# A change to a kernel

A Trainium2 kernel in raw Bass. Each change is traced through the code before it is run; then its result is given, and at the end why.

## The inputs

From the reference program:

~~~python
D_MODEL = 1024
BATCH = 1
SEQ = 1024
DEPTH = 1
DEC_BATCH = 8
DEC_SEQ = 4
PAST_LEN = 1024
PAGE_SIZE = 128
A_HEADS = 8
A_HD = 64
A_QK = 2 * A_HD
A_DV = 2 * A_HD
ROPE_THETA = 10000.0
Q_BLOCK = 128
B_HEADS = 8
B_DK = 128
B_DV = 128
CONV_W = 4
DN_CHUNK = 64
D_FF = 2816
NORM_EPS = 1e-6
A_Q_WIDTH = A_HEADS * A_QK
A_V_WIDTH = A_HEADS * A_DV
B_K_WIDTH = B_HEADS * B_DK
B_V_WIDTH = B_HEADS * B_DV
CONV_CH = 2 * B_K_WIDTH + B_V_WIDTH
IN_SPLITS = (A_Q_WIDTH, A_Q_WIDTH, A_V_WIDTH, CONV_CH, B_V_WIDTH, B_HEADS, B_HEADS, D_MODEL, D_MODEL)
D_IN = sum(IN_SPLITS)
kernel_name = "hybrid_diffattn_gdn_macaron_step"
~~~

The reference program's inputs, by name, type and shape:

~~~text
x_prompt: float32 [1, 1024, 1024]
x_sample: float32 [8, 4, 1024]
cache_k: float32 [1, 80, 128, 8, 128]
cache_v: float32 [1, 80, 128, 8, 128]
state_conv: float32 [1, 8, 3, 3072]
state_delta: float32 [1, 8, 8, 128, 128]
page_table: int32 [8, 8]
ffn1_pre_norm: float32 [1, 1024]
ffn1_w_in: float32 [1, 1024, 5632]
ffn1_w_out: float32 [1, 2816, 1024]
ffn1_post_norm: float32 [1, 1024]
mix_pre_norm: float32 [1, 1024]
w_in: float32 [1, 1024, 9232]
conv_w: float32 [1, 4, 3072]
lambda_q1: float32 [1, 64]
lambda_k1: float32 [1, 64]
lambda_q2: float32 [1, 64]
lambda_k2: float32 [1, 64]
attn_subln: float32 [1, 128]
a_log: float32 [1, 8]
dt_bias: float32 [1, 8]
delta_norm: float32 [1, 128]
w_a_out: float32 [1, 1024, 1024]
w_b_out: float32 [1, 1024, 1024]
w_o: float32 [1, 1024, 1024]
mix_post_norm: float32 [1, 1024]
ffn2_pre_norm: float32 [1, 1024]
ffn2_w_in: float32 [1, 1024, 5632]
ffn2_w_out: float32 [1, 2816, 1024]
ffn2_post_norm: float32 [1, 1024]
~~~

## The kernel

This version passes the check below. Parts that the changes do not touch are left out, as marked.

~~~python
from contextlib import ExitStack
import numpy as np
import concourse.bass as bass
from concourse import mybir
ALU = mybir.AluOpType
ACT = mybir.ActivationFunctionType
F32 = mybir.dt.float32
F32R = mybir.dt.float32r
I32 = mybir.dt.int32
AX = mybir.AxisListType
P = 128
D = 1024
KT = D // P
# ... lines 14 to 16 left out
T = LP + NS
TT = LP // P
CH = T // 3
# ... lines 20 to 27 left out
EPS = 1e-6
# ... lines 29 to 31 left out
OFF_QKVB, OFF_Z, OFF_AB, OFF_GATE = 3072, 6144, 7168, 7184
# ... lines 33 to 39 left out
C_ONE = C_LEV + LEVELS * P
C_MEAN = C_ONE + P
# ... lines 42 to 46 left out
C_SAME = C_MNEW + NB * NS
C_EPS = C_SAME + NS
# ... lines 49 to 85 left out
def cols(c):
    return slice(c * CH, (c + 1) * CH)
def wait(eng, s, value):
    if not (isinstance(value, int) and value <= 0):
        eng.wait_ge(s, value)
def semaphores(nc, ctx, prefix):
    made = []
    def make(name):
        made.append(nc.alloc_semaphore(name=prefix + name))
        return made[-1]
    def give_back():
        nc.clear_and_free_semaphores(made)
        nc.all_engine_barrier()
    ctx.callback(give_back)
    return make
def load_tokens(nc, m, x_prompt, x_sample):
    with ExitStack() as ctx:
        sem = semaphores(nc, ctx, "")
        const_in, turned, moved = sem("ld_const_in"), sem("ld_turned"), sem("ld_moved")
        row_in = [sem("ld_row_in0"), sem("ld_row_in1")]
        rows = ctx.enter_context(nc.sbuf_tensor("rows", [P, 2, D], F32))
        block = ctx.enter_context(nc.Block())
# ... lines 108 to 110 left out
        def _(sp):
            sp.dma_start(m.cst[:, :], m.d_const).then_inc(const_in, 16)
            for k in range(2):
                sp.dma_start(rows[:, k, :], xp[k]).then_inc(row_in[k], 16)
            with sp.Fori(1, TT // 2) as i:
                for k in range(2):
                    sp.wait_ge(turned, 2 * i + k - 1)
                    sp.dma_start(rows[:, k, :], xp[bass.ds(2 * i + k, 1)].rearrange("o p d -> (o p) d")).then_inc(row_in[k], 16)
            sp.wait_ge(turned, TT - 1)
            sp.dma_start(rows[0:NS, 0, :], x_sample.rearrange("b l d -> (b l) d")).then_inc(row_in[0], 16)
        @block.tensor
        def _(pe):
            pe.wait_ge(const_in, 16)
            def turn(k, n):
                for f in range(KT):
                    mm = nc.tensor.transpose(m.ps[:, 2 * k + f // 4, (f % 4) * P:(f % 4) * P + n],
                                             rows[0:n, k, f * P:(f + 1) * P], ident[0:n, 0:n])
                mm.then_inc(turned, 1)
            with pe.Fori(0, TT // 2) as i:
                for k in range(2):
                    pe.wait_ge(row_in[k], 16 * i + 16)
                    pe.wait_ge(moved, 2 * i + k)
                    turn(k, P)
            pe.wait_ge(row_in[0], 16 * (TT // 2) + 16)
            pe.wait_ge(moved, TT)
            turn(0, NS)
        @block.vector
        def _(dve):
            nc.vector.memset(m.warm[:, :], 0.0).then_inc(moved, 1)
            with dve.Fori(0, TT // 2) as i:
                for k in range(2):
                    dve.wait_ge(turned, 2 * i + k + 1)
                    nc.vector.tensor_copy(m.resid[:, :, bass.ds((2 * i + k) * P, P)],
                                          m.ps[:, 2 * k:2 * k + 2, :].rearrange("p b (f t) -> p (b f) t", t=P)).then_inc(moved, 1)
            dve.wait_ge(turned, TT + 1)
            nc.vector.tensor_copy(m.resid[:, :, LP:T],
                                  m.ps[:, 0:2, :].rearrange("p b (f t) -> p (b f) t", t=P)[:, :, 0:NS]).then_inc(moved, 1)
def small_params(nc, m, gains, subln, dnorm, lams, a_log, dt_bias, state_conv, conv_w):
    with ExitStack() as ctx:
        sem = semaphores(nc, ctx, "")
# ... lines 151 to 153 left out
        grow = ctx.enter_context(nc.sbuf_tensor("grow", [P, P], F32))
        lrow = ctx.enter_context(nc.sbuf_tensor("lrow", [1, 8, HD], F32))
        crow = ctx.enter_context(nc.sbuf_tensor("crow", [P, CONV_CH], F32))
        block = ctx.enter_context(nc.Block())
        NR = NB * (CW - 1)
        ident = m.cst[:, C_ID:C_ID + P]
        CT = CONV_CH // P
        @block.sync
        def _(sp):
            for n, g in enumerate(gains):
                sp.dma_start(grow[n * KT:(n + 1) * KT, :], g.rearrange("o (f p) -> (o f) p", p=P)).then_inc(par_in, 16)
            sp.dma_start(grow[6 * KT:6 * KT + 1, :], subln).then_inc(par_in, 16)
            sp.dma_start(grow[6 * KT + 1:NG, :], dnorm).then_inc(par_in, 16)
            for n, l in enumerate(lams):
                sp.dma_start(lrow[0:1, n, :], l).then_inc(par_in, 16)
            sp.dma_start(crow[0:NR, :], state_conv.rearrange("o b w c -> (o b w) c")).then_inc(par_in, 16)
            sp.dma_start(crow[NR:NR + CW, :], conv_w.rearrange("o w c -> (o w) c")).then_inc(par_in, 16)
            sp.dma_start(m.alog[0:H, 0:1], a_log.rearrange("o h -> h o")).then_inc(par_in, 16)
            sp.dma_start(m.alog[0:H, 1:2], dt_bias.rearrange("o h -> h o")).then_inc(par_in, 16)
        @block.tensor
        def _(pe):
            pe.wait_ge(par_in, 16 * 16)
            nc.tensor.transpose(m.ps[:, 0, 0:NG], grow[0:NG, :], ident[0:NG, 0:NG]).then_inc(turned, 1)
            for j in range(CT):
                mm = nc.tensor.transpose(m.ps[:, 1 + j // 12, (j % 12) * 32:(j % 12) * 32 + NR + CW],
                                         crow[0:NR + CW, j * P:(j + 1) * P], ident[0:NR + CW, 0:NR + CW])
            mm.then_inc(turned, 1)
            pe.wait_ge(lam_f, 1)
            nc.tensor.matmul(m.ps[:, 3, 0:1], m.cst[0:1, C_ONE:C_ONE + P], lrow[0:1, 7, 2:3],
                             start=True, stop=True).then_inc(turned, 1)
        @block.vector
        def _(dve):
            dve.wait_ge(turned, 1)
            nc.vector.tensor_copy(m.gain[:, :], m.ps[:, 0, 0:NG]).then_inc(copied, 1)
# ... lines 188 to 195 left out
            nc.vector.tensor_reduce(lrow[0:1, 6, 0:2], lrow[0:1, 4:6, :], AX.X, ALU.add).then_inc(lam_s, 1)
            dve.wait_ge(lam_e, 1)
            nc.vector.scalar_tensor_tensor(out=lrow[0:1, 7, 2:3], in0=lrow[0:1, 7, 0:1], scalar=LAM_INIT,
                                           in1=lrow[0:1, 7, 1:2], op0=ALU.add, op1=ALU.subtract).then_inc(lam_f, 1)
            dve.wait_ge(turned, 3)
            nc.vector.tensor_copy(m.lam[:, 0:1], m.ps[:, 3, 0:1]).then_inc(copied, 1)
            dve.wait_ge(copied, 6)
            nc.vector.tensor_scalar(m.lam[:, 1:2], m.lam[:, 0:1], -1.0, None, ALU.mult).then_inc(copied, 1)
            dve.wait_ge(copied, 7)
            nc.vector.scalar_tensor_tensor(out=m.comb[:, :], in0=m.cst[:, C_MINUS:C_MINUS + 16], scalar=m.lam[:, 1:2],
                                           in1=m.cst[:, C_POS:C_POS + 16], op0=ALU.mult, op1=ALU.add).then_inc(copied, 1)
        @block.scalar
        def _(act):
            act.wait_ge(lam_s, 3)
# ... lines 210 to 273 stand in the diff
        w_in_full = [sem("raw_full0"), sem("raw_full1")]
        hi_done, lo_done, up_mm, down_mm = (sem(n) for n in ("w_hi", "w_lo", "up_mm", "down_mm"))
        silu_done, h_done, h_hi, h_split, down_added = (sem(n) for n in ("silu", "h", "h_hi", "h_split", "down_added"))
        hid_hi = ctx.enter_context(nc.sbuf_tensor(name + "hid_hi", [P, 2, 2, T], F32R))
        hid_lo = ctx.enter_context(nc.sbuf_tensor(name + "hid_lo", [P, 2, 2, T], F32R))
        silu = ctx.enter_context(nc.sbuf_tensor(name + "silu", [P, T], F32))
        hid = ctx.enter_context(nc.sbuf_tensor(name + "hid", [P, T], F32))
        block = ctx.enter_context(nc.Block())
        win = w_in.rearrange("o (f p) n -> p (o f) n", p=P)
# ... lines 283 to 288 left out
        def schedule(eng, up, down):
# ... lines 290 to 292 left out
            with eng.Fori(1, BLK // 2) as i:
# ... lines 294 to 301 left out
        def _(sp):
            def load(unit, k, src, first):
                if not first:
                    sp.wait_ge(lo_done, unit - 1)
                sp.dma_start(m.w_raw[:, k, :].rearrange("p (a n) -> p a n", n=src.shape[-1]), src).then_inc(w_in_full[k], 16)
            def up(b, par, unit, peeled):
                for t in range(2):
                    for g in range(2):
                        load(unit + 2 * t + g, g, win[:, :, bass.ds(g * FF + (2 * b + t) * P, P)],
                             peeled and par == 0 and t == 0)
            def down(b, par, unit, peeled):
                for g in range(2):
                    load(unit + g, g, wout[:, bass.ds(b, 1), :, g * 512:(g + 1) * 512].rearrange("p o t n -> p (o t) n"), False)
            schedule(sp, up, down)
        @block.scalar
        def _(act):
            def high(unit, k):
                act.wait_ge(w_in_full[k], 8 * (unit - k) + 16)
                nc.scalar.copy(m.w_hi[:, k, :], m.w_raw[:, k, :]).then_inc(hi_done, 1)
            def up(b, par, unit, peeled):
                for t in range(2):
                    for g in range(2):
                        act.wait_ge(up_mm, 12 * b + 6 * t + 3 * g + 3)
                        high(unit + 2 * t + g + 2, g)
                        if g == 0:
                            for c in range(3):
                                if not (peeled and par == 0 and t == 0):
                                    act.wait_ge(h_done, 6 * b + 3 * t + c - 2)
                                nc.scalar.activation(silu[:, cols(c)], m.ps[:, c, 0:CH], ACT.Silu).then_inc(silu_done, 1)
                        else:
                            if not peeled and t == 0:
                                act.wait_ge(down_mm, 24 * b - 24)
                            for c in range(3):
                                act.wait_ge(h_done, 6 * b + 3 * t + c + 1)
                                nc.scalar.copy(hid_hi[:, par, t, cols(c)], hid[:, cols(c)]).then_inc(h_hi, 1)
            def down(b, par, unit, peeled):
                for g in range(2):
# ... lines 339 to 341 left out
                    high(unit + g + 2, g)
            high(0, 0)
            high(1, 1)
            schedule(act, up, down)
        @block.vector
        def _(dve):
            def low(unit, k):
                dve.wait_ge(hi_done, unit + 1)
                nc.vector.tensor_tensor(m.w_lo[:, k, :], m.w_raw[:, k, :], m.w_hi[:, k, :].bitcast(F32),
                                        ALU.subtract).then_inc(lo_done, 1)
            def up(b, par, unit, peeled):
                for t in range(2):
                    first = peeled and par == 0 and t == 0
                    low(unit + 2 * t + 2, 0)
                    low(unit + 2 * t + 3, 1)
                    for c in range(3):
# ... lines 358 to 361 left out
                        nc.vector.tensor_tensor(hid[:, cols(c)], silu[:, cols(c)], m.ps[:, 3 + c, 0:CH], ALU.mult).then_inc(h_done, 1)
            def down(b, par, unit, peeled):
                for o in range(KT):
                    for c in range(3):
                        dve.wait_ge(down_mm, 24 * b + 3 * o + c + 1)
                        bank = 3 * (o % 2) + c
                        if peeled:
                            nc.vector.tensor_copy(m.acc[:, o, cols(c)], m.ps[:, bank, 0:CH]).then_inc(down_added, 1)
                        else:
                            dve.wait_ge(down_added, 24 * b + 3 * o + c - 23)
                            nc.vector.tensor_tensor(m.acc[:, o, cols(c)], m.acc[:, o, cols(c)], m.ps[:, bank, 0:CH],
                                                    ALU.add).then_inc(down_added, 1)
# ... lines 374 to 379 left out
        def _(pool):
            def up(b, par, unit, peeled):
                for t in range(2):
                    for c in range(3):
                        pool.wait_ge(h_hi, 6 * b + 3 * t + c + 1)
                        nc.gpsimd.tensor_tensor(hid_lo[:, par, t, cols(c)], hid[:, cols(c)],
                                                hid_hi[:, par, t, cols(c)].bitcast(F32), ALU.subtract).then_inc(h_split, 1)
            def down(b, par, unit, peeled):
                pass
            schedule(pool, up, down)
        @block.tensor
        def _(pe):
            def up(b, par, unit, peeled):
                for t in range(2):
                    for g in range(2):
                        pe.wait_ge(lo_done, unit + 2 * t + g + 1)
# ... lines 396 to 408 left out
            def down(b, par, unit, peeled):
                pe.wait_ge(h_split, 6 * b + 6)
                for o in range(KT):
                    g = o // 4
                    if o % 4 == 0:
                        pe.wait_ge(lo_done, unit + g + 1)
# ... lines 415 to 428 left out
def store_tokens(nc, m, y_prompt, y_sample):
    with ExitStack() as ctx:
        sem = semaphores(nc, ctx, "")
        turned, moved = sem("st_turned"), sem("st_moved")
        stored = [sem("st_stored0"), sem("st_stored1")]
        rows = ctx.enter_context(nc.sbuf_tensor("out_rows", [P, 2, D], F32))
        block = ctx.enter_context(nc.Block())
        yp = y_prompt.rearrange("o (t p) d -> (o t) p d", p=P)
        @block.tensor
        def _(pe):
            for i in range(TT + 1):
                n = P if i < TT else NS
                if i >= 2:
                    pe.wait_ge(moved, i - 1)
                for f in range(KT):
                    mm = nc.tensor.transpose(m.ps[0:n, 2 * (i % 2) + f // 4, (f % 4) * P:(f % 4 + 1) * P],
                                             m.resid[:, f, i * P:i * P + n], m.cst[:, C_ID:C_ID + P])
                mm.then_inc(turned, 1)
        @block.vector
        def _(dve):
            for i in range(TT + 1):
                n = P if i < TT else NS
                dve.wait_ge(turned, i + 1)
                if i >= 2:
                    dve.wait_ge(stored[i % 2], 16 * (i // 2))
                k = i % 2
                nc.vector.tensor_copy(rows[0:n, k, :].rearrange("p (b f) -> p b f", b=2), m.ps[0:n, 2 * k:2 * k + 2, :]).then_inc(moved, 1)
        @block.sync
        def _(sp):
            for i in range(TT + 1):
                sp.wait_ge(moved, i + 1)
                if i < TT:
                    sp.dma_start(yp[i], rows[:, i % 2, :]).then_inc(stored[i % 2], 16)
                else:
                    sp.dma_start(y_sample.rearrange("b l d -> (b l) d"), rows[0:NS, 0, :]).then_inc(stored[0], 16)
            sp.wait_ge(stored[0], 16 * 5)
            sp.wait_ge(stored[1], 16 * 4)
def attention_heads(nc, m, w_in, o_dram, k_prompt, v_prompt, k_sample, v_sample):
# ... lines 467 to 481 left out
    by_dve = {f: n - by_act[f] for f, n in order.items()}
    NA = sum(f[0] in ("value", "key_rows") for f in fills)
    ND = NF - NA
    with ExitStack() as ctx:
        sem = semaphores(nc, ctx, "at_")
        sb = lambda n, s, d=F32: ctx.enter_context(nc.sbuf_tensor("at_" + n, s, d))
        raw_full = [sem("raw_full0"), sem("raw_full1")]
        (hi_done, lo_done, proj_mm, scores_mm, filled, moved_act, moved_dve) = (
            sem(n) for n in ("w_hi", "w_lo", "proj_mm", "scores", "filled", "moved_act", "moved_dve"))
# ... lines 491 to 494 left out
        (scaled, out_ln, out_rstd, out_normed, k_out, o_out) = (
            sem(n) for n in ("scaled", "out_ln", "out_rstd", "out_normed", "k_out", "o_out"))
# ... lines 497 to 517 left out
        block = ctx.enter_context(nc.Block())
# ... lines 519 to 532 left out
        def _(sp):
            sp.dma_start(rope[:, :], m.d_rope).then_inc(rope_in, 16)
            def loads(h, par):
                for u in range(3):
                    k = unit_parity(par, u)
                    if not (isinstance(h, int) and h == 0 and u < 2):
                        sp.wait_ge(lo_done, 3 * h + u - 1)
                    sp.dma_start(m.w_raw[:, k, :].rearrange("p (f n) -> p f n", n=P),
                                 win[:, :, bass.ds(u * D + h * P, P)]).then_inc(raw_full[k], 16)
            schedule(sp, lambda h: loads(h, 0), lambda h, par, more: loads(h + 1, 1 - par) if more else None)
# ... lines 543 to 547 left out
        def _(act):
            def high(h, par, u):
                n, k, full = split_args(h, par, u)
                act.wait_ge(raw_full[k], full)
                nc.scalar.copy(m.w_hi[:, k, :], m.w_raw[:, k, :]).then_inc(hi_done, 1)
            def take(h, par, g, last):
                u, c, bank = g // 3, g % 3, (par + g) % 2
                act.wait_ge(proj_mm, G * h + g + 1)
                if u < 2:
# ... lines 557 to 560 left out
                    for q in range(4):
                        dst = rotx[32 * q:32 * q + 32, g % 2, :]
                        src = m.ps[32 * (q ^ 1):32 * (q ^ 1) + 32, bank, 0:CH]
# ... lines 564 to 589 left out
            def head(h, par, more):
                fb, ab = NF * h + 6, NA * h + 3
                def value(i):
# ... lines 593 to 597 left out
                    nc.scalar.activation(o_rows[:, i, :], m.ps[:, 6 + order[f] % 2, 0:P], ACT.Copy,
                                         scale=inv[:, i % 2, 0:1]).then_inc(moved_act, 1)
# ... lines 600 to 625 left out
        def _(dve):
            def low(h, par, u):
                n, k, _ = split_args(h, par, u)
                dve.wait_ge(hi_done, n + 1)
                nc.vector.tensor_tensor(m.w_lo[:, k, :], m.w_raw[:, k, :], m.w_hi[:, k, :].bitcast(F32),
                                        ALU.subtract).then_inc(lo_done, 1)
# ... lines 632 to 757 left out
        def _(pe):
# ... lines 759 to 788 left out
            def rows(h, par):
                first = isinstance(h, int) and h == 0
                bf, ba, bd = (NF * (h - 1) + 6, NA * (h - 1) + 3, ND * (h - 1) + 3) if not first else (0, 0, 0)
                for kind in ("key_rows", "value_rows"):
                    for n in range(3):
# ... lines 794 to 802 left out
                        src = qk[:, par, 1, :] if kind == "key_rows" else v_raw[:, :]
# ... lines 804 to 861 left out
def attention_sample(nc, m, cache_k, cache_v, page_table, o_dram):
# ... lines 863 to 866 left out
    with ExitStack() as ctx:
        sem = semaphores(nc, ctx, "sa_")
        sb = lambda n, s, d=F32: ctx.enter_context(nc.sbuf_tensor("sa_" + n, s, d))
# ... lines 870 to 875 left out
        sq_done, summed, ln_done, rs_done, normed, gained = (sem(n) for n in ("sq", "summed", "ln", "rs", "normed", "gained"))
# ... lines 877 to 894 left out
        block = ctx.enter_context(nc.Block())
# ... lines 896 to 933 left out
        def _(act):
            def step(b, g):
                n = 2 * b + g
                new, combining, _, _, _ = stages(b, g)
                if new:
# ... lines 939 to 943 left out
                    nc.scalar.activation(pr[:, g, 0:PAST], m.ps[:, 4:6, :].rearrange("p b k -> p (b k)"), ACT.Exp,
                                         bias=nmax[:, g:g + 1], accum_out=den[:, 0:1]).then_inc(exp_done, 1)
# ... lines 946 to 957 left out
        def _(pool):
            nc.gpsimd.memset(qz[:, :, :, :], 0.0).then_inc(q_zero, 1)
# ... lines 960 to 1075 left out
NT = TT + 1
K_G, K_GC, K_EGC, K_EKD, K_BETA, K_BEGC, K_EGT, K_EGTS = range(8)
NCOL = 8
def delta_gates(nc, m, w_in):
    with ExitStack() as ctx:
        sem = semaphores(nc, ctx, "dg_")
        sb = lambda n, s, d=F32: ctx.enter_context(nc.sbuf_tensor("dg_" + n, s, d))
        raw_full, hi_done, lo_done, prod = (sem(n) for n in ("raw_full", "hi", "lo", "prod"))
        shifted, negabs, exp_neg, logged, soft, g_done, beta_done = (
            sem(n) for n in ("shifted", "negabs", "exp_neg", "logged", "soft", "g", "beta"))
        turned, moved, seq_done, summed, zeroed, part, exped, b_done = (
            sem(n) for n in ("turned", "moved", "seq", "summed", "zeroed", "part", "exped", "b"))
        raw = sb("raw", [P, KT, 16])
        hi = sb("hi", [P, KT, 16], F32R)
        lo = sb("lo", [P, KT, 16], F32R)
        x = sb("x", [H, T])
        na = sb("na", [H, T])
        lg = sb("lg", [H, T])
# ... lines 1094 to 1098 left out
        tmp = sb("tmp", [P, NT, H])
        block = ctx.enter_context(nc.Block())
# ... lines 1101 to 1104 left out
        def _(sp):
            sp.dma_start(raw[:, :, :], w_in.rearrange("o (f p) n -> p (o f) n", p=P)[:, :, OFF_AB:OFF_AB + 16]).then_inc(raw_full, 16)
# ... lines 1107 to 1185 left out
def delta_heads(nc, m, w_in, o_dram, state, conv_prompt, conv_sample, delta_prompt, delta_sample):
    with ExitStack() as ctx:
        sem = semaphores(nc, ctx, "dl_")
        sb = lambda n, s, d=F32: ctx.enter_context(nc.sbuf_tensor("dl_" + n, s, d))
        raw_full = [sem("raw_full0"), sem("raw_full1")]
        hi_done, lo_done, proj_mm, taken = (sem(n) for n in ("w_hi", "w_lo", "proj_mm", "taken"))
        padded, conv_done, silu_done, tail_done, tail_mm, tail_moved, tail_out = (
            sem(n) for n in ("padded", "conv", "silu", "tail", "tail_mm", "tail_moved", "tail_out"))
        tok_mm, tok_moved, squared, sum_sq, ln_done, rs_done, rs_q, normed = (
# ... lines 1195 to 1233 left out
        block = ctx.enter_context(nc.Block())
# ... lines 1235 to 1247 left out
        def tile(t):
            return (P, slice(t * P, (t + 1) * P)) if t < TT else (NS, slice(0, NS))
# ... lines 1250 to 1266 left out
        def _(act):
            def high(n, k):
                act.wait_ge(raw_full[k], 8 * (n - k) + 16)
                nc.scalar.copy(m.w_hi[:, k, :], m.w_raw[:, k, :]).then_inc(hi_done, 1)
# ... lines 1271 to 1297 left out
            def head(h, more):
# ... lines 1299 to 1306 left out
                sq = bt[:, :, 0:2, :]
# ... lines 1308 to 1376 left out
        def _(dve):
            def low(n, k):
                dve.wait_ge(hi_done, n + 1)
                nc.vector.tensor_tensor(m.w_lo[:, k, :], m.w_raw[:, k, :], m.w_hi[:, k, :].bitcast(F32), ALU.subtract).then_inc(lo_done, 1)
# ... lines 1381 to 1506 left out
        def _(pool):
# ... lines 1508 to 1511 left out
            def head(h, more):
# ... lines 1513 to 1542 left out
                nc.gpsimd.tensor_tensor(km[:, :, :], kd[0:NS, TT:TT + 1, :].to_broadcast([NS, NB, P]),
                                                m.cst[0:NS, C_SEQ:C_SEQ + NB].rearrange("p (b o) -> p b o", o=1).to_broadcast([NS, NB, P]), ALU.mult).then_inc(km_done, 1)
                pool.wait_ge(tail_moved, h + 1)
                for n, (dst, a, b) in enumerate(((conv_prompt, 0, 3), (conv_sample, 3, 27))):
                    rows = dst.rearrange("o b w (k h d) -> (o b w) k h d", k=3, d=P)
                    pool.dma_start(rows[:, :, bass.ds(h, 1), :].rearrange("r k o d -> r k (o d)"), tails[a:b, :, :]).then_inc(tail_out, 16)
                pool.wait_ge(z_done, 3 * h + 3)
                pool.dma_start(o_dram[bass.ds(h, 1)].rearrange("o p t -> (o p) t"), zs[:, :]).then_inc(out_done, 16)
                pool.wait_ge(s_done, (TT + 2) * (h + 1))
                pool.dma_start(delta_prompt.rearrange("o b h k v -> (o b h) k v")[bass.ds(h, 1)].rearrange("o k v -> (o k) v"), st[:, :]).then_inc(state_out, 16)
                pool.dma_start(delta_sample.rearrange("o b h k v -> k (o b) h v")[:, :, bass.ds(h, 1), :].rearrange("k b o v -> k b (o v)"), sts[:, :, :]).then_inc(state_out, 16)
# ... lines 1554 to 1558 left out
        def _(pe):
# ... lines 1560 to 1563 left out
            def group(u, c, n):
                if c == 0:
                    pe.wait_ge(lo_done, n + 1)
                wait(pe, taken, 3 * n + c - 1)
# ... lines 1568 to 1577 left out
            def head(h, more):
                S = (TT + 2) * h
                pe.wait_ge(silu_done, 3 * h + 3)
                for t in range(NT):
                    n, r = tile(t)
                    if t < 2:
                        wait(pe, z_done, 3 * h)
                    else:
                        pe.wait_ge(tok_moved, NT * h + t - 1)
                    for u in range(3):
                        src = cs[:, u, t * P:(t + 1) * P] if t < TT else css[:, u, :]
# ... lines 1589 to 1591 left out
                wait(pe, s_done, S)
# ... lines 1593 to 1598 left out
                for t in range(NT):
                    n, r = tile(t)
                    if t < 2:
                        wait(pe, z_done, 3 * h)
                        wait(pe, o_moved, S)
# ... lines 1604 to 1725 left out
                nc.tensor.transpose(m.ps[0:NS, 5, 0:P], vnt[:, 1, :], ident).then_inc(o_mm, 1)
                pe.wait_ge(o_normed, h + 1)
                for g in range(3):
                    for j in range(4 if g < 2 else 1):
                        n = P if g < 2 else NS
                        mm = nc.tensor.transpose(m.ps[:, 2 + g, j * P:j * P + n], orow[0:n, 4 * g + j, :], ident[0:n, 0:n])
                    mm.then_inc(d_mm, 1)
            schedule(pe, first, head)
def split_pair(nc, m, name, src=None, dram=None):
# ... lines 1735 to 1776 stand in the diff
        gated = kind in ("gate", "gate_add")
        def schedule(eng, unit):
            unit(0, 0, True, False)
            unit(1, 1, True, False)
            with eng.Fori(1, units // 2 - 1) as i:
                unit(2 * i, 0, False, False)
                unit(2 * i + 1, 1, False, False)
            unit(units - 2, 0, False, True)
            unit(units - 1, 1, False, True)
        @block.sync
        def _(sp):
# ... lines 1788 to 1799 stand in the diff
                act.wait_ge(raw_full[k], 8 * (n - k) + 16)
                nc.scalar.copy(m.w_hi[:, k, :], m.w_raw[:, k, :]).then_inc(hi_done, 1)
            def unit(n, k, first, last):
                if kind == "sigmoid":
                    for c in range(3):
                        act.wait_ge(prod, 3 * n + c + 1)
                        if not first and c == 0:
                            act.wait_ge(gate_io[k], 8 * (n - k))
                        nc.scalar.activation(gb[:, k, cols(c)], m.ps[:, 3 * k + c, 0:CH], ACT.Sigmoid).then_inc(taken, 1)
                else:
                    act.wait_ge(prod, 3 * n + 3)
                if not last:
                    high(n + 2, k)
            high(0, 0)
            high(1, 1)
            schedule(act, unit)
        @block.vector
        def _(dve):
            def low(n, k):
                dve.wait_ge(hi_done, n + 1)
                nc.vector.tensor_tensor(m.w_lo[:, k, :], m.w_raw[:, k, :], m.w_hi[:, k, :].bitcast(F32), ALU.subtract).then_inc(lo_done, 1)
            def unit(n, k, first, last):
                if kind != "sigmoid":
                    for c in range(3):
                        bank = m.ps[:, 3 * k + c, 0:CH]
                        dst = m.acc[:, bass.ds(n, 1), cols(c)].rearrange("p o t -> p (o t)")
                        dve.wait_ge(prod, 3 * n + c + 1)
                        if kind == "copy":
                            nc.vector.tensor_scalar(dst, bank, 1.0, None, ALU.mult).then_inc(taken, 1)
                            continue
                        dve.wait_ge(gate_io[k], 8 * (n - k) + 16)
                        if kind == "gate":
                            nc.vector.tensor_tensor(dst, bank, gb[:, k, cols(c)], ALU.mult).then_inc(taken, 1)
                        else:
                            nc.vector.tensor_tensor(gb[:, k, cols(c)], bank, gb[:, k, cols(c)], ALU.mult).then_inc(scaled, 1)
                            dve.wait_ge(scaled, 3 * n + c + 1)
                            nc.vector.tensor_tensor(dst, dst, gb[:, k, cols(c)], ALU.add).then_inc(taken, 1)
                if not last:
                    low(n + 2, k)
            low(0, 0)
            low(1, 1)
            schedule(dve, unit)
        if kind == "sigmoid":
            @block.gpsimd
            def _(pool):
                with pool.Fori(0, units // 2) as i:
                    for k in range(2):
                        pool.wait_ge(taken, 6 * i + 3 * k + 3)
                        pool.dma_start(gates[bass.ds(2 * i + k, 1)].rearrange("o p t -> (o p) t"), gb[:, k, :]).then_inc(gate_io[k], 16)
                for k in range(2):
                    pool.wait_ge(gate_io[k], 8 * units)
        @block.tensor
        def _(pe):
            def unit(n, k, first, last):
                pe.wait_ge(lo_done, n + 1)
                for c in range(3):
                    if not first:
                        pe.wait_ge(taken, 3 * n + c - 5)
                    for f in range(KT):
                        for j, (a, x) in enumerate(((m.w_hi, m.p_hi), (m.w_hi, m.p_lo), (m.w_lo, m.p_hi))):
                            mm = nc.tensor.matmul(m.ps[:, 3 * k + c, 0:CH], a[:, k, f * P:(f + 1) * P], x[:, f, cols(c)],
# ... lines 1861 to 1874 stand in the diff
    with ExitStack() as ctx:
        def sb(name, shape, dt=F32, to=ctx):
            return to.enter_context(nc.sbuf_tensor(name, shape, dt))
        m = Memory()
        m.d_const, m.d_rope = io["c_const"], io["c_rope"]
        d_resid = nc.dram_tensor("d_resid", (P, KT, T), F32, kind="Internal").ap()
        d_gates = nc.dram_tensor("d_gates", (2 * KT, P, T), F32, kind="Internal").ap()
        d_oa = nc.dram_tensor("d_oa", (H, P, T), F32, kind="Internal").ap()
        d_ob = nc.dram_tensor("d_ob", (H, P, T), F32, kind="Internal").ap()
        m.cst = sb("cst", [P, NCONST])
        m.gain = sb("gain", [P, 6 * KT + 2])
# ... lines 1886 to 1891 left out
        m.p_hi = sb("p_hi", [P, KT, T], F32R)
        m.p_lo = sb("p_lo", [P, KT, T], F32R)
        m.w_raw = sb("w_raw", [P, 2, D])
        m.w_hi = sb("w_hi", [P, 2, D], F32R)
        m.w_lo = sb("w_lo", [P, 2, D], F32R)
        m.ps = ctx.enter_context(nc.psum_tensor("ps", [P, 8, 512], F32))
        with ExitStack() as step:
            m.resid = sb("resid1", [P, KT, T], to=step)
            load_tokens(nc, m, io["x_prompt"], io["x_sample"])
            small_params(nc, m, [io[n] for n in ("ffn1_pre_norm", "ffn1_post_norm", "mix_pre_norm", "mix_post_norm",
                                                 "ffn2_pre_norm", "ffn2_post_norm")],
                         io["attn_subln"], io["delta_norm"], [io[n] for n in ("lambda_q1", "lambda_k1", "lambda_q2", "lambda_k2")],
# ... lines 1904 to 1915 stand in the diff
            m.v_s = sb("v_s", [NS, H, P], to=step)
            attention_heads(nc, m, io["w_in"], d_oa, io["k_prompt"], io["v_prompt"], io["k_sample"], io["v_sample"])
            attention_sample(nc, m, io["cache_k"], io["cache_v"], io["page_table"], d_oa)
        with ExitStack() as step:
            m.cols = sb("cols", [P, H, NCOL, NT], to=step)
            delta_gates(nc, m, io["w_in"])
            delta_heads(nc, m, io["w_in"], d_ob, io["state_delta"], io["conv_prompt"], io["conv_sample"],
# ... lines 1923 to 1939 stand in the diff
        "lambda_q1", "lambda_k1", "lambda_q2", "lambda_k2", "attn_subln", "a_log", "dt_bias", "delta_norm",
        "w_a_out", "w_b_out", "w_o", "mix_post_norm", "ffn2_pre_norm", "ffn2_w_in", "ffn2_w_out", "ffn2_post_norm"]
_OUTS = [("y_prompt", (1, LP, D)), ("y_sample", (NB, LS, D)),
         ("k_prompt", (1, 1, LP, H, P)), ("v_prompt", (1, 1, LP, H, P)),
         ("conv_prompt", (1, 1, CW - 1, CONV_CH)), ("delta_prompt", (1, 1, H, P, P)),
         ("k_sample", (1, NB, LS, H, P)), ("v_sample", (1, NB, LS, H, P)),
         ("conv_sample", (1, NB, CW - 1, CONV_CH)), ("delta_sample", (1, NB, H, P, P))]
def kernel(**inputs):
# ... lines 1948 to 1950 left out
    arrays, io = {}, {}
    named = {n: np.ascontiguousarray(inputs[n]) for n in _INS}
    named["c_const"], named["c_rope"] = shape_constants()
    for name, a in named.items():
        arrays[f"in_{name}_dram"] = a
        io[name] = nc.dram_tensor(f"in_{name}_dram", a.shape, mybir.dt.from_np(a.dtype), kind="ExternalInput").ap()
    for name, shape in _OUTS:
        io[name] = nc.dram_tensor(f"out_{name}_dram", shape, F32, kind="ExternalOutput").ap()
    program(nc, io)
    r = _run(nc, [arrays], core_ids=[0])
    return tuple(r.results[0][f"out_{name}_dram"] for name, _ in _OUTS)
~~~

## The check

Each version is built for the chip and then run in the instruction-level simulator with its race detector on. The run must end, and the outputs must be finite and agree with the reference within bounds. A version can fail by a data race, a semaphore race, a deadlock, NaN or inf, wrong values, a read of memory that it has not written, or a refusal by the build. The simulator fills memory that was never written with NaN and refuses most reads of bytes that still belong to an earlier tile.

## Change 1, to the kernel above

~~~diff
--- before.py
+++ after.py
@@ -210,64 +210,108 @@
             nc.scalar.activation(lrow[0:1, 7, 0:2], lrow[0:1, 6, 0:2], ACT.Exp).then_inc(lam_e, 1)
             act.wait_ge(par_in, 16 * 16)
             nc.scalar.activation(m.alog[0:H, 2:3], m.alog[0:H, 0:1], ACT.Exp).then_inc(alog_exp, 1)
-def norm(nc, m, name, x, gain, to_pair=False, coef=None):
+def norms(nc, m, name, post=None, pre=None):
+    HALF = KT // 2
+    chunks = ([("post", c) for c in range(3)] if post else []) + ([("pre", c) for c in range(3)] if pre is not None else [])
     with ExitStack() as ctx:
         sem = semaphores(nc, ctx, name)
-        squared_act, squared_dve, summed, logged, rstd_done, scaled, hi_done, lo_done = (
-            sem(n) for n in ("squared_act", "squared_dve", "summed", "logged", "rstd", "scaled", "hi", "lo"))
-        sq = ctx.enter_context(nc.sbuf_tensor(name + "sq", [P, 2, T], F32))
-        lg = ctx.enter_context(nc.sbuf_tensor(name + "lg", [P, T], F32))
-        rstd = ctx.enter_context(nc.sbuf_tensor(name + "rstd", [P, T], F32))
-        tmp = ctx.enter_context(nc.sbuf_tensor(name + "tmp", [P, 2, T], F32))
+        squared, summed, averaged, inverted, rooted, scaled, added, hi_done, lo_pool, lo_dve = (
+            sem(n) for n in ("squared", "summed", "averaged", "inverted", "rooted", "scaled", "added", "hi", "lo_pool", "lo_dve"))
+        sb = lambda n, s: ctx.enter_context(nc.sbuf_tensor(name + n, s, F32))
+        sq = sb("squares", [P, 2, HALF, CH])
+        rstd = sb("rstd", [P, 6, CH])
+        tmp_pre = sb("tmp_pre", [P, 3, HALF, CH]) if pre is not None else None
         block = ctx.enter_context(nc.Block())
+        def tiles(kind, c, a):
+            return (post[0] if kind == "post" else m.resid)[:, a * HALF:(a + 1) * HALF, cols(c)]
+        by_dve = (2, 5)
+        def wait_low(eng, h):
+            if h in by_dve:
+                eng.wait_ge(lo_dve, 1 + by_dve.index(h))
+            else:
+                eng.wait_ge(lo_pool, 1 + h - sum(x < h for x in by_dve))
         @block.scalar
         def _(act):
-            for f in range(0, KT, 2):
-                if f >= 2:
-                    act.wait_ge(summed, f - 1)
-                nc.scalar.activation(sq[:, 0, :], x[:, f, :], ACT.Square).then_inc(squared_act, 1)
-            act.wait_ge(summed, KT)
-            nc.scalar.activation(lg[:, :].rearrange("p (c t) -> p c t", c=3), m.ps[:, 0:3, 0:CH], ACT.Ln,
-                                 bias=m.cst[:, C_EPS:C_EPS + 1]).then_inc(logged, 1)
-            act.wait_ge(logged, 1)
-            nc.scalar.activation(rstd[:, :], lg[:, :], ACT.Exp, scale=-0.5).then_inc(rstd_done, 1)
-            if to_pair:
-                for f in range(KT):
-                    act.wait_ge(scaled, f + 1)
-                    nc.scalar.copy(m.p_hi[:, f, :], tmp[:, f % 2, :]).then_inc(hi_done, 1)
+            def squares(k):
+                kind, c = chunks[k]
+                if kind == "pre" and post:
+                    act.wait_ge(added, c + 1)
+                for a in range(2):
+                    wait(act, summed, 2 * k + a - 1)
+                    nc.scalar.activation(sq[:, a, :, :], tiles(kind, c, a), ACT.Square).then_inc(squared, 1)
+            def root(k):
+                act.wait_ge(inverted, k + 1)
+                nc.scalar.activation(rstd[:, k, :], rstd[:, k, :], ACT.Sqrt).then_inc(rooted, 1)
+            def high(k):
+                for a in range(2):
+                    h = 2 * chunks[k][1] + a
+                    act.wait_ge(scaled, (3 * KT if post else 0) + HALF * (h + 1))
+                    nc.scalar.copy(m.p_hi[:, a * HALF:(a + 1) * HALF, cols(chunks[k][1])], tmp_pre[:, h % 3, :, :]).then_inc(hi_done, 1)
+            n = len(chunks)
+            squares(0)
+            squares(1)
+            for k in range(n):
+                root(k)
+                if k + 2 < n and not (post and k + 2 == 3 and pre is not None):
+                    squares(k + 2)
+                if post and pre is not None and k == 2:
+                    squares(3)
+                if chunks[k][0] == "pre":
+                    high(k)
         @block.vector
         def _(dve):
-            for f in range(1, KT, 2):
-                if f >= 3:
-                    dve.wait_ge(summed, f - 1)
-                nc.vector.tensor_tensor(sq[:, 1, :], x[:, f, :], x[:, f, :], ALU.mult).then_inc(squared_dve, 1)
-            dve.wait_ge(rstd_done, 1)
-            for f in range(KT):
-                if f >= 2 and to_pair:
-                    dve.wait_ge(lo_done, f - 1)
-                if f >= 2 and not to_pair:
-                    dve.wait_ge(hi_done, f - 1)
-                nc.vector.scalar_tensor_tensor(out=tmp[:, f % 2, :], in0=x[:, f, :], scalar=m.gain[:, gain + f:gain + f + 1],
-                                               in1=rstd[:, :], op0=ALU.mult, op1=ALU.mult).then_inc(scaled, 1)
-                if not to_pair:
-                    dve.wait_ge(scaled, f + 1)
-                    nc.vector.scalar_tensor_tensor(out=m.resid[:, f, :], in0=tmp[:, f % 2, :], scalar=coef,
-                                                   in1=m.resid[:, f, :], op0=ALU.mult, op1=ALU.add).then_inc(hi_done, 1)
-        if to_pair:
+            def average(k):
+                kind, c = chunks[k]
+                dve.wait_ge(summed, 2 * k + 2)
+                nc.vector.tensor_scalar(rstd[:, k, :], m.ps[:, k, 0:CH], EPS, post[2] ** 2 if kind == "post" else 1.0,
+                                        ALU.add, ALU.mult).then_inc(averaged, 1)
+                dve.wait_ge(averaged, k + 1)
+                nc.vector.reciprocal(rstd[:, k, :], rstd[:, k, :]).then_inc(inverted, 1)
+            def low(h):
+                c, a = h // 2, h % 2
+                dve.wait_ge(hi_done, h + 1)
+                f = slice(a * HALF, (a + 1) * HALF)
+                nc.vector.tensor_tensor(m.p_lo[:, f, cols(c)], tmp_pre[:, h % 3, :, :], m.p_hi[:, f, cols(c)].bitcast(F32), ALU.subtract).then_inc(lo_dve, 1)
+            def scale(k):
+                kind, c = chunks[k]
+                dve.wait_ge(rooted, k + 1)
+                for f in range(KT):
+                    h = 2 * c + f // HALF
+                    if kind == "pre":
+                        if f % HALF == 0 and h >= 3:
+                            wait_low(dve, h - 3)
+                        if f == 5 and h == 3:
+                            low(2)
+                    x, gain = (post[0], post[1]) if kind == "post" else (m.resid, pre)
+                    dst = x[:, f, cols(c)] if kind == "post" else tmp_pre[:, h % 3, f % HALF, :]
+                    nc.vector.scalar_tensor_tensor(out=dst, in0=x[:, f, cols(c)], scalar=m.gain[:, gain + f:gain + f + 1],
+                                                   in1=rstd[:, k, :], op0=ALU.mult, op1=ALU.mult).then_inc(scaled, 1)
+                if kind == "post":
+                    dve.wait_ge(scaled, KT * (c + 1))
+                    nc.vector.tensor_tensor(m.resid[:, :, cols(c)], m.resid[:, :, cols(c)], post[0][:, :, cols(c)], ALU.add).then_inc(added, 1)
+            for k in range(len(chunks)):
+                average(k)
+                scale(k)
+            if pre is not None:
+                low(5)
+        if pre is not None:
             @block.gpsimd
             def _(pool):
-                for f in range(KT):
-                    pool.wait_ge(hi_done, f + 1)
-                    nc.gpsimd.tensor_tensor(m.p_lo[:, f, :], tmp[:, f % 2, :], m.p_hi[:, f, :].bitcast(F32),
-                                            ALU.subtract).then_inc(lo_done, 1)
+                for h in (0, 1, 3, 4):
+                    c, a = h // 2, h % 2
+                    pool.wait_ge(hi_done, h + 1)
+                    f = slice(a * HALF, (a + 1) * HALF)
+                    nc.gpsimd.tensor_tensor(m.p_lo[:, f, cols(c)], tmp_pre[:, h % 3, :, :], m.p_hi[:, f, cols(c)].bitcast(F32),
+                                            ALU.subtract).then_inc(lo_pool, 1)
         @block.tensor
         def _(pe):
-            for f in range(KT):
-                pe.wait_ge(squared_dve if f % 2 else squared_act, f // 2 + 1)
-                for c in range(3):
-                    mm = nc.tensor.matmul(m.ps[:, c, 0:CH], m.cst[:, C_MEAN:C_MEAN + P], sq[:, f % 2, cols(c)],
-                                          start=(f == 0), stop=(f == KT - 1))
-                mm.then_inc(summed, 1)
+            for k in range(len(chunks)):
+                for a in range(2):
+                    pe.wait_ge(squared, 2 * k + a + 1)
+                    for f in range(HALF):
+                        mm = nc.tensor.matmul(m.ps[:, k, 0:CH], m.cst[:, C_MEAN:C_MEAN + P], sq[:, a, f, :],
+                                              start=(a == 0 and f == 0), stop=(a == 1 and f == HALF - 1))
+                    mm.then_inc(summed, 1)
 def ffn(nc, m, name, w_in, w_out):
     with ExitStack() as ctx:
         sem = semaphores(nc, ctx, name)
@@ -1735,42 +1779,36 @@
     with ExitStack() as ctx:
         sem = semaphores(nc, ctx, name)
         hi_done, lo_done = sem("hi"), sem("lo")
-        full = [sem("full0"), sem("full1")]
-        tmp = ctx.enter_context(nc.sbuf_tensor(name + "tmp", [P, 2, T], F32))
+        BUFS = 4
+        full = [sem(f"full{k}") for k in range(BUFS)]
+        tmp = ctx.enter_context(nc.sbuf_tensor(name + "tmp", [P, BUFS if src is None else 1, T], F32))
         block = ctx.enter_context(nc.Block())
-        def tile(a, f):
-            return a[:, bass.ds(f, 1), :].rearrange("p o t -> p (o t)")
-        def part(f, k):
-            return tmp[:, k, :] if src is None else tile(src, f)
+        def part(f):
+            return tmp[:, f % BUFS, :] if src is None else src[:, f, :]
         if src is None:
             @block.sync
             def _(sp):
-                for k in range(2):
-                    sp.dma_start(tmp[:, k, :], dram[k]).then_inc(full[k], 16)
-                with sp.Fori(1, KT // 2) as i:
-                    for k in range(2):
-                        sp.wait_ge(lo_done, 2 * i + k - 1)
-                        sp.dma_start(tmp[:, k, :], dram[bass.ds(2 * i + k, 1)].rearrange("o p t -> (o p) t")).then_inc(full[k], 16)
+                for f in range(KT):
+                    wait(sp, lo_done, f - BUFS + 1)
+                    sp.dma_start(tmp[:, f % BUFS, :], dram[f]).then_inc(full[f % BUFS], 16)
         @block.scalar
         def _(act):
-            with act.Fori(0, KT // 2) as i:
-                for k in range(2):
-                    if src is None:
-                        act.wait_ge(full[k], 16 * i + 16)
-                    nc.scalar.copy(tile(m.p_hi, 2 * i + k), part(2 * i + k, k)).then_inc(hi_done, 1)
+            for f in range(KT):
+                if src is None:
+                    act.wait_ge(full[f % BUFS], 16 * (f // BUFS + 1))
+                nc.scalar.copy(m.p_hi[:, f, :], part(f)).then_inc(hi_done, 1)
         @block.vector
         def _(dve):
-            with dve.Fori(0, KT // 2) as i:
-                for k in range(2):
-                    dve.wait_ge(hi_done, 2 * i + k + 1)
-                    nc.vector.tensor_tensor(tile(m.p_lo, 2 * i + k), part(2 * i + k, k), tile(m.p_hi, 2 * i + k).bitcast(F32),
-                                            ALU.subtract).then_inc(lo_done, 1)
-def linear(nc, m, name, w, col0, units, kind, gates=None):
+            for f in range(KT):
+                dve.wait_ge(hi_done, f + 1)
+                nc.vector.tensor_tensor(m.p_lo[:, f, :], part(f), m.p_hi[:, f, :].bitcast(F32), ALU.subtract).then_inc(lo_done, 1)
+def linear(nc, m, name, w, col0, units, kind, gates=None, beside=None):
     with ExitStack() as ctx:
         sem = semaphores(nc, ctx, name)
         raw_full = [sem("raw_full0"), sem("raw_full1")]
         gate_io = [sem("gate_io0"), sem("gate_io1")]
         hi_done, lo_done, prod, taken, scaled = (sem(n) for n in ("w_hi", "w_lo", "prod", "taken", "scaled"))
+        moved = sem("moved")
         gb = ctx.enter_context(nc.sbuf_tensor(name + "gb", [P, 2, T], F32))
         block = ctx.enter_context(nc.Block())
         win = w.rearrange("o (f p) n -> p (o f) n", p=P)
@@ -1788,12 +1826,16 @@
             def unit(n, k, first, last):
                 if not first:
                     sp.wait_ge(lo_done, n - 1)
+                elif k == 1 and beside is not None:
+                    sp.dma_start(*beside).then_inc(moved, 16)
                 sp.dma_start(m.w_raw[:, k, :].rearrange("p (f n) -> p f n", n=P), win[:, :, bass.ds(col0 + n * P, P)]).then_inc(raw_full[k], 16)
                 if gated:
                     if not first:
                         sp.wait_ge(taken, 3 * n - 3)
                     sp.dma_start(gb[:, k, :], gates[bass.ds(n, 1)].rearrange("o p t -> (o p) t")).then_inc(gate_io[k], 16)
             schedule(sp, unit)
+            if beside is not None:
+                sp.wait_ge(moved, 16)
         @block.scalar
         def _(act):
             def high(n, k):
@@ -1861,14 +1903,6 @@
                                                   start=(f == 0 and j == 0), stop=(f == KT - 1 and j == 2))
                     mm.then_inc(prod, 1)
             schedule(pe, unit)
-def move(nc, name, dst, src):
-    with ExitStack() as ctx:
-        moved = semaphores(nc, ctx, "")(name)
-        block = ctx.enter_context(nc.Block())
-        @block.sync
-        def _(sp):
-            sp.dma_start(dst, src).then_inc(moved, 16)
-            sp.wait_ge(moved, 16)
 class Memory:
     pass
 def program(nc, io):
@@ -1904,12 +1938,10 @@
                          io["a_log"], io["dt_bias"], io["state_conv"], io["conv_w"])
             m.acc = sb("acc1", [P, KT, T], to=step)
             with ExitStack():
-                norm(nc, m, "n1", m.resid, 0, to_pair=True)
+                norms(nc, m, "n1_", pre=0)
                 ffn(nc, m, "f1", io["ffn1_w_in"], io["ffn1_w_out"])
-                norm(nc, m, "n2", m.acc, KT, coef=0.5)
-                norm(nc, m, "n3", m.resid, 2 * KT, to_pair=True)
-            move(nc, "resid_out", d_resid, m.resid[:, :, :])
-        linear(nc, m, "g1", io["w_in"], OFF_GATE, 2 * KT, "sigmoid", gates=d_gates)
+                norms(nc, m, "n2_", post=(m.acc, KT, 2.0), pre=2 * KT)
+            linear(nc, m, "g1", io["w_in"], OFF_GATE, 2 * KT, "sigmoid", gates=d_gates, beside=(d_resid, m.resid[:, :, :]))
         with ExitStack() as step:
             m.q_s = sb("q_s", [P, H, NS], to=step)
             m.k_s = sb("k_s", [P, H, NS], to=step)
@@ -1923,17 +1955,16 @@
                         io["delta_prompt"], io["delta_sample"])
         m.resid = sb("resid2", [P, KT, T])
         m.acc = sb("acc2", [P, KT, T])
-        move(nc, "resid_in", m.resid[:, :, :], d_resid)
         split_pair(nc, m, "oa_", dram=d_oa)
-        linear(nc, m, "wa_", io["w_a_out"], 0, KT, "gate", gates=d_gates[0:KT])
+        linear(nc, m, "wa_", io["w_a_out"], 0, KT, "gate", gates=d_gates[0:KT],
+               beside=(m.resid[:, :, :], d_resid))
         split_pair(nc, m, "ob_", dram=d_ob)
         linear(nc, m, "wb_", io["w_b_out"], 0, KT, "gate_add", gates=d_gates[KT:2 * KT])
         split_pair(nc, m, "mx_", src=m.acc)
         linear(nc, m, "wo_", io["w_o"], 0, KT, "copy")
-        norm(nc, m, "n4", m.acc, 3 * KT, coef=1.0)
-        norm(nc, m, "n5", m.resid, 4 * KT, to_pair=True)
+        norms(nc, m, "n4_", post=(m.acc, 3 * KT, 1.0), pre=4 * KT)
         ffn(nc, m, "f2", io["ffn2_w_in"], io["ffn2_w_out"])
-        norm(nc, m, "n6", m.acc, 5 * KT, coef=0.5)
+        norms(nc, m, "n6_", post=(m.acc, 5 * KT, 2.0))
         store_tokens(nc, m, io["y_prompt"], io["y_sample"])
 _INS = ["x_prompt", "x_sample", "cache_k", "cache_v", "state_conv", "state_delta", "page_table",
         "ffn1_pre_norm", "ffn1_w_in", "ffn1_w_out", "ffn1_post_norm", "mix_pre_norm", "w_in", "conv_w",
~~~

### Trace

1. The diff, hunk by hunk.
- `norm` becomes `norms`. It has chunks "post" 0..2 and "pre" 0..2, and buffers `sq` [P,2,4,352], `rstd` [P,6,352] and `tmp_pre` [P,3,4,352]. It uses PSUM banks 0..5 by `k`, and semaphores squared, summed, averaged, inverted, rooted, scaled, added, hi, lo_pool, lo_dve.
- `split_pair`: loops unrolled, four `tmp` slots, four `full` semaphores.
- `linear`: optional `beside` DMA with semaphore `moved`.
- `move` is removed.
- `program`: n1_ (pre only), n2_ (post and pre), n4_ (post and pre), n6_ (post only); `linear` g1 moves inside the scope of `m.resid`.

2. Sizes. T = 1024 + 32 = 1056 and CH = 352. `sq` is 2·4·352·4 = 11264 B, `rstd` 8448 B, `tmp_pre` 16896 B, 36608 B together. `ffn` allocates 16896 + 16896 + 4224 + 4224 = 42240 B beside the same resid and acc, so `norms` needs less than that. `split_pair` with four slots takes 16896 B, also less than 42240 B, under resid2 and acc2, which stand when f2 runs. Each chunk's sum is 352 fp32, inside one 2 KiB bank.

3. Operands. The PE writes PSUM; VectorE reads it in `nc.vector.tensor_scalar(rstd[:, k, :], m.ps[:, k, 0:CH], ...)`, a single PSUM input. GpSimd touches only `m.p_lo`, `tmp_pre` and `m.p_hi`, all SBUF. The matmul operands `m.cst` and `sq` are both F32. Is the new formula right? It is sqrt(1/((ms+eps)·c²)), which for c = 2.0 gives 0.5/rms, matching the old `coef=0.5`. The values agree.

4. Call n1_: `post` is None, `pre=0`, n = 3. `pre is not None` holds for 0. ACT runs squares(0) with waits -1 and 0, both skipped by `wait`, so squared reaches 2. squares(1) waits summed 1 and 2, which the PE gives after squared 1 and 2. Slot `a` of `sq` was last used by chunk k-1, whose sum number is 2(k-1)+a+1 = 2k+a-1, exactly the wait value. Then root(0) waits inverted 1; average(0) supplies it after summed 2. squares(2) waits summed 3 and 4, available from chunk 1.

5. n1_, the `tmp_pre` ring. scale(0) fills h=0,1 and scaled reaches 8; high(0) waits 4 and 8. scale(1), f=0..3, fills h=2 (scaled 12). At f=4, h=3 reuses slot 0: `wait_low(dve, 0)` is lo_pool ≥ 1, and the pool raises it after hi_done 1, so both readers of slot 0 are finished. At f=5, `low(2)` waits hi_done 3. Could this be circular? The ACT copy for h=2 waits scaled 12, already reached, and root(1) precedes it with inverted 2 already given. No cycle. scale(2): h=4 waits lo_pool 2, and h=5 waits lo_dve 1, raised by low(2). Final `low(5)` waits hi_done 6; high(2) waits scaled 20 and 24. The pool ends with lo_pool 4. n1_ finishes.

6. n1_, banks and same-engine hazards. DVE reads bank k after summed 2k+2, while the PE writes only banks above k. The `rstd` slot is ordered by averaged, inverted and rooted between its in-place writes, so read-after-write on one engine is closed by `dve.wait_ge(averaged, k + 1)` rather than by queue order.

7. Call n2_: post = (m.acc, 8, 2.0), pre = 16, chunks 0..5, n = 6. The ACT loop must be expanded:
- squares(0), squares(1): squared = 4.
- k=0: root(0); k+2 = 2 < 6 and not 3, so squares(2): squared = 6. Its waits, summed 3 and 4, are met.
- k=1: root(1); k+2 = 3 with post and pre, so it is skipped.
- k=2: root(2); k+2 = 4 < 6 and 4 is not 3, so the first `if` calls squares(4). Only the next `if`, with `k == 2`, calls squares(3).

8. Is squares(4) able to pass before squares(3)? It first waits `added` ≥ 2 (c = 1). DVE adds chunks 0 and 1 after scaled 8 and 16, needing only rooted 1 and 2, so this passes. Then a = 0: `wait(act, summed, 2 * k + a - 1)` is summed ≥ 7.

9. Who can raise summed to 7? Only the PE's `mm.then_inc(summed, 1)`, once per (k, a) in order. Chunks 0, 1, 2 give 6. The seventh is chunk 3, a = 0, behind `pe.wait_ge(squared, 2 * k + a + 1)` = squared ≥ 7. Increments of squared so far number 6, and the seventh would come from ACT: either squares(4) after this wait, or squares(3) behind it. ACT waits for summed 7, the PE waits for squared 7.

10. Could another engine release it? DVE finishes scale(2) after rooted 3, then average(3) waits summed 8. The pool waits hi_done 1, which high(3) on ACT would raise much later. Neither DVE nor the pool increments squared or summed. All four engines are stuck, whatever the timing, since every value is a constant.

11. Does the post chain contain a race met before this? acc chunk c is overwritten in `scale` after rooted, which follows the squares of that chunk through summed; the add waits `scaled, KT * (c + 1)`. Chunks are disjoint columns, so ACT's squares on later chunks do not overlap. Nothing there.

12. Remaining places, briefly. `split_pair`: the load of f waits lo_done f-3, meaning part f-4 was subtracted, which frees slot f%4; `full[f%4]` reaches 16·(f//4+1) with one transfer in flight per slot. `linear` with `beside` waits `moved` 16 at the end, and g1 now runs while `m.resid` still exists. For wa_, resid is next read in n4_, behind that wait. n6_ has n = 3 and `pre` None: squares(2) is issued at k=0 and no ordering swap occurs. n4_ repeats the shape of n2_.

13. Weighing. The one fault is the order of squares(4) before squares(3) in n2_ (and again in n4_). It is certain on every schedule, and n1_ before it traces clean. The forecast is a hang of ACT and PE in n2_, with summed and squared both at 6 and both engines waiting for 7.

Verdict before the run: it deadlocks (chance of passing: 2 in 100).

### Result

The version deadlocked.

~~~text
DeadlockException: Deadlock detected!
simulate(): machine quiescent with 58 timeline(s) still parked — deadlock:
  core 0 I-4400: parked on SemWait { wait: SyncWait { sync_type: semaphore, id: 101, ant_name: Some("n2_summed"), wait_mode: sem_ge_imm, wait_value: Some(7), wait_reg: None }, receive_overhead_ns: 8 }
  core 0 I-4479: parked on SemWait { wait: SyncWait { sync_type: semaphore, id: 101, ant_name: Some("n2_summed"), wait_mode: sem_ge_imm, wait_value: Some(8), wait_reg: None }, receive_overhead_ns: 7 }
[cut]
~~~

## Trying a fix

Steps 7 to 10 found this. The parked wait on `n2_summed` for 7 is the first wait of `squares(4)`; the one for 8 fits `average(3)` in step 10. The rest is cut. `squares(3)` must precede `squares(4)`, in the body that n4_ shares.

~~~diff
--- before.py
+++ after.py
@@ -253,8 +253,8 @@
             for k in range(n):
                 root(k)
+                if post and pre is not None and k == 2:
+                    squares(3)
                 if k + 2 < n and not (post and k + 2 == 3 and pre is not None):
                     squares(k + 2)
-                if post and pre is not None and k == 2:
-                    squares(3)
                 if chunks[k][0] == "pre":
                     high(k)
~~~

After `root(2)`, `squares(3)` needs added 1 and summed 5 and 6, all reachable; its two increments let the PE give 7 and 8, which `squares(4)` needs. `squares(5)` then needs added 3 and summed 9 and 10. The `tmp_pre` ring follows as in n1_, with scaled offset by 24. No space or count changes. The remaining risk is a fault behind the hang, in the later `linear` or `split_pair` calls, judged small. Chance of passing: 90 in 100.

The patched version passed the check.

The pass confirms the order 0 to 5: `n2_` ends, and so does `n4_`, which runs the same body. The patch cures the fault by swapping two `if` blocks; `squares(3)` still comes after `root(2)`, so nothing of the change is given up and no wait is added. `split_pair` and `beside` passed with it, in a run that did not test them alone; the patched version was not run on a chip. The parked wait for 7 is the first wait of `squares(4)` on `summed`, not its first wait of all: it waits for `added` 2 before that, as step 8 has it.

## Why change 1 failed

The rule comes from the code: one in-order queue must issue its squares in the order in which the PE counts them, because each stage waits for the sum that the stage before it feeds. Before the change, `norm` walked `f` upward on ACT, on VectorE and on the PE, so no stage could overtake another in its own engine's queue.

A chip would hang too: the Trainium skill's page on PSUM calls the ScalarE queue strict FIFO, and its page on debugging hangs lists unsatisfiable waits as a cause (not run).

The trace in hindsight. The forecast was right. Steps 7 to 9 decided it, by writing out the ACT loop; step 10 predicted DVE's wait, which agrees with the message. Step 2 rests on the fit of the earlier `ffn` buffers and on left-out definitions of sizes, and the run reached `n2_`, past the build. The failing run did not reach `n4_` or the later `split_pair` and `linear` calls, `beside` in wa_ included; the patched version passed with `split_pair` and `linear` unchanged. Step 13's repeat in `n4_` follows from the same code.

To carry over. When a software-pipelined loop issues stages ahead through special-case conditions, write out the call order for each case that the conditions tell apart and compare it with the order in which the consumer counts its semaphore.
